# A change to a kernel

A Trainium2 kernel in Tile. Each change is traced through the code before it is run; then its result is given, and at the end why.

## The inputs

From the reference program:

~~~python
D_MODEL = 1024
BATCH = 1
SEQ = 512
DEPTH = 2
D_NSA = 512
D_LRU = 512
D_CONV = 512
D_MIX = D_NSA + D_LRU + D_CONV
HEAD_DIM = 64
N_HEADS = D_NSA // HEAD_DIM
N_KV = 2
N_REP = N_HEADS // N_KV
KV_W = N_KV * HEAD_DIM
L_CMP = 32
S_CMP = 16
CMP_HIDDEN = 256
L_SLC = 64
K_SEL = 16
WINDOW = 512
Q_BLOCK = 128
N_BRANCH = 3
ROPE_THETA = 10000.0
LRU_BLOCKS = 8
LRU_BLOCK_W = D_LRU // LRU_BLOCKS
LRU_CONV = 4
LRU_C = 8.0
CONV_K = 31
EPS = 1e-6
NEG = -1e30
FORCE = 1e4
COL_SIZES = (D_NSA, KV_W, KV_W, KV_W, KV_W, KV_W, KV_W, N_HEADS * N_BRANCH,
             D_NSA, D_LRU, D_LRU, D_CONV, D_CONV, D_CONV)
N_IN = D_NSA * 2 + KV_W * 6 + N_HEADS * N_BRANCH + D_LRU * 2 + D_CONV * 3
GRID_W = 64
MEM_LEN = 256
NEG_2 = -1e30
A_HEADS = 8
A_KV_HEADS = 2
B_HEADS = 8
B_KV_HEADS = 2
B_WINDOW = 128
C_HEADS = 8
C_Q_RANK = 256
C_KV_RANK = 128
C_NOPE = 64
C_ROPE = 32
C_V = 64
D_HEADS = 8
D_WIN_R = 8
D_WIN_C = 16
X_HEADS = 4
X_HEAD_DIM = 128
IN_AB = sum(AB_SIZES)
def setup_inputs(seed=0):
    out = dict(first_inputs(seed))
    for name, value in second_inputs(seed + 1).items():
        if name != "x":
            out[name + "_2"] = value
    return out
def setup_inputs(seed=0):
    import zlib
    import numpy as np
    out = dict(_drawn_inputs(seed))
    spreads = {}
    factors = {'norm_g': 3.485,
     'b_gate': 8.0,
     'cmp_pos': 8.0,
     'lru_b_a': 8.0,
     'lru_b_i': 8.0,
     'conv_dw_b': 3.587,
     'conv_ln_g': 6.511,
     'conv_ln_b': 7.163,
     'g_mix_2': 3.475,
     'g_qa_2': 8.0,
     'g_ka_2': 8.0,
     'sink_b_2': 64.0,
     'g_cq_2': 8.0,
     'g_ckv_2': 8.0,
     'rpb_d_2': 6.407,
     'g_xq_2': 7.287,
     'g_mem_2': 4.42}
    for name, (base, spread) in spreads.items():
        noise = np.random.default_rng([zlib.crc32(name.encode()), seed]).standard_normal(out[name].shape)
        drawn = base * np.exp(spread * noise) if base else spread * noise
        out[name] = __import__('jax').numpy.asarray(drawn.astype(out[name].dtype))
    for name, factor in factors.items():
        out[name] = (out[name] * factor).astype(out[name].dtype)
    return out
~~~

## The kernel

This version passes the check below. Parts that the changes do not touch are left out, as marked.

~~~python
from contextlib import ExitStack
import numpy as np
import concourse.bacc as _bacc
import concourse.bass as bass
import concourse.tile as tile
from concourse import mybir
from concourse.bass_utils import run_bass_kernel_spmd
F32 = mybir.dt.float32
F32R = mybir.dt.float32r
I32 = mybir.dt.int32
AF = mybir.ActivationFunctionType
ALU = mybir.AluOpType
AX = mybir.AxisListType.X
P = 128
T = 512
NQ = 4
D = 1024
KD = 8
EPS = 1e-6
BIG = 1e30
DEPTH = 2
FF = 2816
NF = FF // P
MEM = 256
CONV_K = 31
CPB = 8
FG = (6, 6, 5, 5)
FFN_ORDER = "pppspssddsssddssddddsdsdsddddssddddpdssdsddsdd"
KINDS = [c for c in FFN_ORDER if c in "ps"]
A_ = np.arange
def _r(a, n):
    return np.arange(a, a + n)
Q0, KC0, VC0, KS0, VS0, KW0, VW0, GL0, ZN0, UL0, ZL0, GA0, GB0, ZC0 = (
    0, 512, 640, 768, 896, 1024, 1152, 1280, 1304, 1816, 2328, 2840, 3352, 3864)
def _pair(base, j):
    return np.concatenate([_r(base + 64 * j, 64), _r(base + 64 * (4 + j), 64)])
def _blk(key, idx, rows, cols):
    return (key, idx, rows, cols)
def _cols_in1():
    order = []
    for c in range(4):
        order.append(("gb", c, _r(GB0 + P * c, P)))
        order.append(("ga", c, _r(GA0 + P * c, P)))
    for c in range(4):
        order.append(("ul", c, _r(UL0 + P * c, P)))
    return order
def plan():
    ph = {}
    def dense(name, key, idx, ncols, ktiles):
        ph[name] = [_blk(key, idx, kr, nc_) for nc_ in ncols for kr in ktiles]
    def kt(n):
        return [_r(P * k, P) for k in range(n)]
    pad24 = np.concatenate([_r(GL0, 24), -np.ones(P - 24, np.int64)])
    for l in range(DEPTH):
# ... lines 55 to 63 left out
        for kv in range(2):
            ph[f"c1{l}{kv}"] = [
                _blk("cmp_w1", (l, kv),
                     np.concatenate([_r(64 * a, 64), _r(64 * (a + 16), 64)]), _r(P * h, P))
                for h in range(2) for a in range(16)]
        ph[f"c2{l}"] = (
            [_blk("cmp_w2", (l, 0), kr, np.concatenate([_r(0, 64), _r(0, 64)])) for kr in kt(2)]
            + [_blk("cmp_w2", (l, 1), kr, np.concatenate([_r(0, 64), -np.ones(64, np.int64)]))
               for kr in kt(2)])
        ph[f"lru{l}"] = [("bd", key, l, c) for c in range(4) for key in ("lru_w_a", "lru_w_i")]
        dense(f"pw2{l}", "conv_w_pw2", (l,), [_r(P * n, P) for n in range(4)], kt(4))
        nsa_rows = [_pair(0, j) for j in range(4)]
        for nm, rows in (("oc", [_r(1024 + P * k, P) for k in range(4)]),
# ... lines 77 to 79 left out
    w = ("w_in_ab_2", (0,))
    dense("ab_a", *w, [_r(512, P)] + [_pair(0, j) for j in range(4)], kt(8))
    dense("ab_b", *w, [_r(768 + 512, P)] + [_pair(768, j) for j in range(4)], kt(8))
    ph["ab_v"] = [_blk(*w, kr, c) for kr in kt(8) for c in (_r(640, P), _r(1408, P))]
    for nm, b in (("oa", 0), ("ob", 512)):
        dense(nm, "w_out_ab_2", (0,), [_r(P * n, P) for n in range(8)],
              [_pair(b, j) for j in range(4)])
    w = ("w_in_cd_2", (0,))
    for p in range(4):
        dense(f"d{p}", *w, [_r(b + P * p, P) for b in (416, 928, 1440)], kt(8))
    padkr = np.concatenate([_r(384, 32), _r(384, 32), _r(384, 32), _r(384, 32)])
    dense("cin", *w, [_r(0, P), _r(P, P), _r(256, P), padkr], kt(8))
    dense("crope", "w_uq_2", (0,),
          [np.concatenate([_r(96 * (4 * g + j) + 64, 32) for j in range(4)]) for g in range(2)],
          kt(2))
    for p in range(4):
        a, b = 2 * p, 2 * p + 1
        ph[f"c{p}"] = (
            [_blk("w_uq_2", (0,), kr, np.concatenate([_r(96 * a, 64), _r(96 * b, 64)]))
             for kr in kt(2)]
            + [_blk("w_ukv_2", (0,), _r(0, P), np.concatenate([_r(P * a + o, 64), _r(P * b + o, 64)]))
               for o in (0, 64)])
    for nm, b in (("ocd_c", 0), ("ocd_d", 512)):
        dense(nm, "w_out_cd_2", (0,), [_r(P * n, P) for n in range(8)],
              [_r(b + P * k, P) for k in range(4)])
    for l in range(DEPTH):
        dense(f"xk{l}", "w_xkv_2", (l,), [_r(P * n, P) for n in range(4)], kt(8))
        ph[f"xv{l}"] = [_blk("w_xkv_2", (l,), kr, _r(512 + P * n, P)) for kr in kt(8) for n in range(4)]
        dense(f"xq{l}", "w_xq_2", (l,), [_r(P * n, P) for n in range(4)], kt(8))
        dense(f"xo{l}", "w_xo_2", (l,), [_r(P * n, P) for n in range(8)], kt(4))
        f0 = 0
        for g, n in enumerate(FG):
            for i in range(f0, f0 + n):
                gc, uc = _r(P * i, P), _r(FF + P * i, P)
                if KINDS[i] == "p":
                    dense(f"gu{l}_{i}", "w_gate_up_2", (l,), [gc, uc], kt(8))
                    continue
                ph[f"gu{l}_{i}"] = [
                    _blk("w_gate_up_2", (l,), _r(P * (4 * c + 2 * q + k), P), cols)
                    for c in range(2) for k, cols in ((0, gc), (1, gc), (1, uc), (0, uc)) for q in range(2)]
            dense(f"dn{l}{g}", "w_down_2", (l,), [_r(P * m, P) for m in range(8)],
                  [_r(P * (f0 + i), P) for i in range(n)])
            f0 += n
    return ph
PLAN = plan()
def chunk_size(name):
    return 6 if name.startswith("vg") else CPB
CHUNK0 = {}
_n = 0
for _k, _v in PLAN.items():
    CHUNK0[_k] = _n
    _n += -(-len(_v) // chunk_size(_k))
NCHUNK = _n
def pack_weights(a):
    ws = np.zeros((NCHUNK, P, CPB * P), np.float32)
    for name, blocks in PLAN.items():
        cs = chunk_size(name)
        for b, spec in enumerate(blocks):
            dst = ws[CHUNK0[name] + b // cs][:, (b % cs) * P:(b % cs + 1) * P]
            if spec[0] == "bd":
                _, key, l, c = spec
                dst[0:64, 0:64] = a[key][l, 2 * c]
                dst[64:128, 64:128] = a[key][l, 2 * c + 1]
                continue
            key, idx, rows, cols = spec
            w = a[key][idx]
# ... lines 146 to 149 left out
    def __init__(self):
        self.at = {}
        self.parts = []
        self.n = 0
    def add(self, name, arr):
        arr = np.asarray(arr)
        arr = arr.reshape(P, -1)
        self.at[name] = (self.n, arr.shape[1])
        self.parts.append(arr)
        self.n += arr.shape[1]
    def table(self):
        return np.ascontiguousarray(np.concatenate(self.parts, axis=1).astype(np.float32))
def _v(vec):
    return np.asarray(vec).reshape(-1, P).T
# ... lines 164 to 166 left out
        for nm in ("norm_g", "g_mix_2", "g_xq_2", "g_mem_2", "g_ffn_2"):
            c.add(f"{nm}{l}", _v(a[nm][l]))
        c.add(f"lcw{l}", np.asarray(a["lru_conv_w"][l]).reshape(4, 4, P).transpose(2, 1, 0))
        for nm in ("lru_conv_b", "lru_b_a", "lru_b_i", "lru_lam", "conv_dw_b", "conv_ln_g", "conv_ln_b"):
            c.add(f"{nm}{l}", _v(a[nm][l]))
        c.add(f"dww{l}", np.asarray(a["conv_dw_w"][l]).reshape(CONV_K, 4, P).transpose(2, 1, 0))
        for kv in range(2):
# ... lines 174 to 180 left out
    for nm in ("g_qa_2", "g_ka_2"):
# ... lines 182 to 194 left out
    for par in range(2):
# ... lines 196 to 224 left out
    def ang(pos, dim):
        inv = (10000.0 ** (-np.arange(0, dim, 2, dtype=np.float64) / dim)).astype(np.float32)
        return (pos.astype(np.float32)[:, None] * inv[None, :]).astype(np.float32)
# ... lines 228 to 238 left out
def three(q, k):
    return [(q[0], k[0]), (q[1], k[0]), (q[0], k[1])]
CONSTS = build_consts()
CONST_TABLE = CONSTS.table()
ROPE_TABLES = build_tables()
PCOLS = None
class Net:
    SLOTS = {"xh": 16, "a": 16, "d": 4, "n": 2, "z": 8, "c": 4, "p": 6}
    NPT = 6
    REV = ()
    XPRI, XN = 2000000, 4
    CROSS0 = "kNqkkqAqkkqAAAAAAA"
    CROSS1 = "kNkqqkqAqkkAAAAAAA"
    AB = "bbbbbAsAsAsrAssArArArrABooBBBooBBoBooomB"
    WPRI = 1000000
    RPRI = 900000
    NW = {"w": 6}
    CD_FIRST = "000iiii01rAA111B2rB2223CC333DD4D444"
    CD_SECOND = "65E565EoooF6oFG7G77oHooHm"
    CFG = {
        "b": dict(lay="msssstto", spare="msss", dense="ms", tok="ssss", stat="t", ahead=1, pv=-200, sc="vvvv", cp=0, low=-4000, wp=0),
        "a": dict(lay="msssstto", spare="msss", dense="ms", tok="ssss", stat="t", ahead=1, pv=-200, sc="vvvv", cp=0, low=-4000, wp=0),
        "x": dict(lay="mmssttoo", spare="mmss", dense="ms", tok="mmss", stat="t", ahead=1, pv=-200, sc="avav", cp=0, low=-4000, wp=0),
        "f": dict(lay="mmssttoo", spare="mmss", dense="ms", tok="mmoo", stat="o", ahead=1, pv=-200, sc="avav", cp=0, low=-4000, wp=0),
        "c": dict(lay="msssstto", spare="msss", dense="ms", tok="ssss", stat="t", ahead=1, pv=-200, sc="vvvv", cp=0, low=-4000, wp=0),
    }
    def __init__(self, tc, ctx, ap, pcols):
        self.tc, self.nc, self.ap, self.pc = tc, tc.nc, ap, pcols
        pool = lambda name, **k: ctx.enter_context(tc.tile_pool(name=name, **k))
        self.cp = pool("cp", bufs=1)
        self.sp = pool("sp", bufs=1)
        self.pp = None
        self.nchunk = self.nsplit = self.wp = 0
        self.held = []
        self.ncopy = 0
        self.twice = False
        self.late = None
        self.pins, self.last = "", {}
        self.mhl, self.rsm = [], None
        self.exps = []
        self.spare = []
        self.quiet, self.ndense = True, 0
    def f(self, tag, name, shape=(P, T), dt=F32):
        return self.sp.tile(list(shape), dt, name=name, tag=tag, bufs=self.SLOTS[tag])
    def r(self, tag, name, shape=(P, T)):
        return self.f(tag, name, shape, F32R)
    def pt(self, name, shape=(P, 2, T), dt=F32R):
        return self.sp.tile(list(shape), dt, name=name, tag="pt", bufs=self.NPT)
    def small(self, name, shape, dt=F32, bufs=4):
        return self.sp.tile(list(shape), dt, name=name, tag=f"sm_{name}", bufs=bufs)
    def lay(self, layout):
        if self.pp is not None:
            self.pp.__exit__(None, None, None)
        self.pp = self.tc.tile_pool(name="pp", bufs=1, space=bass.MemoryType.PSUM)
        self.pool, self.banks = self.pp.__enter__(), layout
        self.exps = []
    def enter(self, stage):
        self.c = self.CFG[stage]
        if self.c["lay"] != self.banks:
            self.lay(self.c["lay"])
    def ps(self, use):
        return self.pool.tile([P, T], F32, name=f"ps_{use}", tag=use, bufs=self.banks.count(use))
    def par(self, name, i=0, n=1):
        o, w = self.pc.at[name]
        t = self.params0 if o + i + n <= KD else self.params
        return t[:, o + i:o + i + n]
    def con(self, name, i=0, n=None):
        o, w = CONSTS.at[name]
        return self.consts[:, o + i:o + i + (w if n is None else n)]
    def mul(self, out, a, b, eng=None):
        (eng or self.nc.vector).tensor_tensor(out=out, in0=a, in1=b, op=ALU.mult)
    def add(self, out, a, b, eng=None):
        (eng or self.nc.vector).tensor_tensor(out=out, in0=a, in1=b, op=ALU.add)
    def sub(self, out, a, b, eng=None):
        (eng or self.nc.vector).tensor_tensor(out=out, in0=a, in1=b, op=ALU.subtract)
    def stt(self, out, a, s, b, op0=ALU.mult, op1=ALU.mult):
        self.nc.vector.scalar_tensor_tensor(out=out, in0=a, scalar=s, in1=b, op0=op0, op1=op1)
    def ts(self, out, a, s1, s2=None, op0=ALU.mult, op1=ALU.add):
        if s2 is None:
            self.nc.vector.tensor_scalar(out=out, in0=a, scalar1=s1, scalar2=None, op0=op0)
        else:
            self.nc.vector.tensor_scalar(out=out, in0=a, scalar1=s1, scalar2=s2, op0=op0, op1=op1)
    def act(self, out, in_, func, **k):
        return self.nc.scalar.activation(out, in_, func, **k)
    def run_of(self, fns, after=None):
        first = last = fns[0]()
        if after is not None:
            self.tc.add_manual_dep(
                first.ins, after.ins.name,
                mybir.DependencyInfo(mybir.DependencyClass.Sync, mybir.DependencyReason.DATA), reason="run_of")
        with self.tc.high_priority(offset=self.RPRI), self.tc.issue_after(first.ins):
            for fn in fns[1:]:
                last = fn()
        return last
    def split(self, hi, lo, src, scale=None):
        if scale is None:
            self.nc.scalar.copy(hi, src)
            self.sub(lo, src, hi.bitcast(F32))
        else:
            self.act(hi, src, AF.Copy, scale=scale)
            self.stt(lo, src, scale, hi.bitcast(F32), op1=ALU.subtract)
    def hl(self, tag, src, name="h"):
        h, l = self.r(tag, name + "h"), self.r(tag, name + "l")
        self.split(h, l, src)
        return h, l
    def mm3(self, out, a, b, first, last):
        (ah, al), (bh, bl) = a, b
        mm = self.nc.tensor.matmul
        mm(out, ah, bh, start=first, stop=False)
        mm(out, ah, bl, start=False, stop=False)
        return mm(out, al, bh, start=False, stop=last)
    def weights(self, name, raw=False, keep=0):
        cs = chunk_size(name)
        nb = len(PLAN[name])
        nc = self.nc
        for c in range(-(-nb // cs)):
            n = min(cs, nb - c * cs) * P
            self.nchunk += 1
            with self.tc.high_priority(offset=self.WPRI * (4 if self.nchunk == 1 else 1)):
                w = lambda nm, dt, tag: self.sp.tile([P, CPB * P], dt, name=nm, tag=tag, bufs=self.NW[tag])
                wr = w("wr", F32, "w")
                nc.sync.dma_start(out=wr[:, :n], in_=self.ap["ws"][CHUNK0[name] + c][:, :n])
                if not raw:
                    if c < keep:
                        wh, wl = (self.pt(nm, [P, CPB * P]) for nm in ("wkh", "wkl"))
                    else:
                        wh, wl = w("wh", F32R, "w"), w("wl", F32R, "w")
                    nc.scalar.copy(wh[:, :n], wr[:, :n])
                    self.nsplit += 1
                    g = self.nsplit % 4 < self.wp
                    self.sub(wl[:, :n], wr[:, :n], wh[:, :n].bitcast(F32), nc.gpsimd if g else None)
            for b in range(n // P):
                yield wr[:, b * P:(b + 1) * P] if raw else (wh, wl, b * P)
    def wblk(self, w, n=P):
        wh, wl, o = next(w)
        return wh[:, o:o + n], wl[:, o:o + n]
    def dense_tile(self, w, rhs):
        self.ndense += 1
        tags = self.c["dense"] if self.quiet else "m"
        ps = self.ps(self.spare.pop(0) if self.spare else tags[self.ndense % len(tags)])[:, :rhs[0][0].shape[-1]]
        for k, b in enumerate(rhs):
            last = self.mm3(ps, self.wblk(w), b, k == 0, k == len(rhs) - 1)
        if self.late is not None:
            late, self.late = self.late, None
            with self.tc.issue_after(last.ins):
                late()
        return ps
    def tok_major(self, name, xhl, ncol, nblk, evac, tokens=T, after=None):
        w = self.weights(name)
        nt = tokens // P
        tags = self.c["tok"]
        pss = [self.ps(tags[i])[:, :ncol] for i in range(nt)]
        mm = self.nc.tensor.matmul
        for k, (h, l) in enumerate(xhl):
            wh, wl, o = next(w)
            for _ in range(nblk - 1):
                next(w)
            bh, bl = wh[:, o:o + ncol], wl[:, o:o + ncol]
            last = k == len(xhl) - 1
            for i in range(nt):
                sl = slice(i * P, (i + 1) * P)
                mm(pss[i], h[:, sl], bh, start=k == 0, stop=False)
                mm(pss[i], h[:, sl], bl, start=False, stop=False)
                mm(pss[i], l[:, sl], bh, start=False, stop=last)
        for i in range(nt):
            evac(i, pss[i])
# ... lines 405 to 432 left out
    def row_stats(self, srcs, ntok=T):
        n = ntok // P
        ps = self.ps(self.c["stat"])
        for c in range(n):
            for i, src in enumerate(srcs):
                self.nc.tensor.matmul(ps[:, c:c + 1], src[:, c * P:(c + 1) * P], self.con("ones"),
                                      start=i == 0, stop=i == len(srcs) - 1)
        return ps[:, :n]
    def bcast(self, cols, n):
        ps = self.ps(self.c["stat"])
        for c in range(n):
            self.nc.tensor.matmul(ps[:, c * P:(c + 1) * P], cols[:, c:c + 1].to_broadcast([P, P]),
                                  self.con("ident"), start=True, stop=True)
        return ps[:, :n * P]
    def sumsq(self, tiles, ntok=T, eng=None):
        acc, n = None, len(tiles)
        for i, x in enumerate(tiles):
            s = self.f("n", "sq")[:, :ntok]
            self.act(s, x, AF.Square)
            if acc is None:
                acc = s
            elif i < n - 1 or eng is None:
                self.add(acc, acc, s, eng or self.nc.gpsimd)
        return [acc, s] if eng is not None else [acc]
    def rb_tile(self, rs, n):
        rb = self.sp.tile([P, T], F32, name="rb", tag="rb", bufs=2)[:, :n * P]
        self.nc.scalar.copy(rb, self.bcast(rs, n))
        return rb
    def rstd(self, sq, width, ntok=T, eng=None):
        n = ntok // P
        m, rs = (self.small(f"{nm}{n}", [P, n]) for nm in ("m", "rs"))
        self.ts(m, self.row_stats(sq, ntok), 1.0 / width, EPS)
        self.rsqrt(rs, m, n, eng)
        return rs, self.rb_tile(rs, n)
    def norm(self, gname):
        sq = self.sumsq(self.X)
        out = self.normed(lambda k: self.par(gname, k))
        def late():
            self.rs, self.RB = self.rstd(sq, D)
        self.late = late
        self.spare = list(self.c["spare"])
        return out
    def normed(self, g):
        out = []
        for k in range(KD):
            h, l = self.r("xh", "xh"), self.r("xh", "xl")
            self.split(h, l, self.X[k], g(k))
            out.append((h, l))
        return out
# ... lines 482 to 517 left out
        self.spare = list(self.c["spare"])
        return out
    def residual_tiles(self, name, rhs):
        w = self.weights(name)
        for n in range(KD):
            assert len(rhs) * KD == len(PLAN[name])
            ps = self.dense_tile(w, rhs)
            self.add(self.X[n], ps, self.X[n])
            yield
    def residual(self, name, rhs):
        for _ in self.residual_tiles(name, rhs):
            pass
# ... lines 530 to 554 left out
    def rope_swap(self, src, half=32):
        sw = self.f("d", "rs_")
        for b in range(P // half):
            o = b ^ 1
            self.nc.scalar.dma_start(out=sw[half * b:half * b + half], in_=src[half * o:half * o + half])
        return sw
    def rope_apply(self, src, sw, tab):
        c, s = tab
        self.mul(src, src, c)
        self.mul(sw, sw, s)
        self.add(src, src, sw, self.nc.gpsimd if self.c is self.CFG["b"] else None)
        return src
    def rope(self, src, tab, half=32):
        return self.rope_apply(src, self.rope_swap(src, half), tab)
# ... lines 569 to 582 left out
        for _ in range(4):
# ... lines 584 to 592 left out
        self.act(cos, ab, AF.Sin, scale=-1.0, bias=self.con("halfpi"))
# ... lines 594 to 597 left out
    def tab_tiles(self):
        return [self.sp.tile([P, T], F32, name=f"tab{i}", tag="tab", bufs=2) for i in range(2)]
    def load_tab(self, i):
        ts = self.tab_tiles()
        for j, t in enumerate(ts):
            self.nc.sync.dma_start(out=t, in_=self.ap["tables"][2 * i + j])
        return ts
    def silu_tiles(self, name, xhl, out):
        w = self.weights(name)
        for c in range(4):
            ps = self.dense_tile(w, xhl)
            z = self.f("z", "z")
            self.stt(z, ps, 0.5, self.RB)
            th = self.f("d", "zt")
            self.act(th, z, AF.Tanh)
            self.stt(z, th, 1.0, z, op0=ALU.add)
            out.append(z)
            yield
    def attn(self, heads, jr, start, stop, M, done=None, mask=None, gate=None, sink=None, order=(0, 2), pre=None):
        nc = self.nc
        nh = len(heads)
        self.quiet = False
        for pr in order:
            ii = (pr, pr + 1)
            mn, sm, sc = (self.small(nm, [P, nh, 2]) for nm in ("mn", "sm", "sc"))
            pt = {}
            ws = [(jr(i)[1] - jr(i)[0] + 1) * P for i in ii]
            np_ = len(heads[0][0])
            shared = nh > 1 and sum(ws) <= T
            run = []
            for a, i in enumerate(ii):
                j0, j1 = jr(i)
                w = ws[a]
                if a == 0 or not shared:
                    banks = [self.ps("s") for _ in heads]
                    o = 0
                ss = [bank[:, o:o + w] for bank in banks]
                o += w
                sl, ks = slice(i * P, (i + 1) * P), slice(j0 * P, (j1 + 1) * P)
                for n in range(np_):
                    for s, hd in list(zip(ss, heads))[::-1]:
                        q, k = hd[0][n]
                        run.append(lambda s=s, q=q, k=k, n=n, sl=sl, ks=ks: nc.tensor.matmul(
                            s, q[:, sl], k[:, ks], start=n == 0, stop=n == np_ - 1))
                pt[a] = ss
                if shared and a == 0:
                    continue
                freed = len(self.exps) + nh - 1 - self.banks.count("s")
                self.last["p"] = self.run_of(run, self.exps[freed] if nh > 1 and freed >= 0 else None)
                run = []
                for n, hd in enumerate(heads):
                    for c in range(2) if shared else (a,):
                        s, m = pt[c][n], mn[:, n, c:c + 1]
                        if mask is not None:
                            self.last["v"] = nc.vector.tensor_tensor_reduce(
                                out=s, in0=s, in1=mask(n, ii[c]), scale=1.0,
                                scalar=3e38 if hd[3] is None else hd[3], op0=ALU.add, op1=ALU.min, accum_out=m)
                        else:
                            self.last["v"] = nc.vector.tensor_reduce(out=m, in_=s, op=ALU.min, axis=AX)
                        p = self.f("p", "p")[:, :ws[c]]
                        e = self.act(p, s, AF.Exp, scale=-1.0, bias=m, accum_out=sm[:, n, c:c + 1])
                        pt[n, c] = p
                    self.exps.append(e)
            if sink is not None:
                es = self.small("es", [P, nh, 2])
                self.add(es, mn, sink)
                self.act(es, es, AF.Exp)
                self.add(sm, sm, es)
            nc.vector.reciprocal(out=sc, in_=sm)
            if gate is not None:
                self.mul(sc, sc, gate(pr))
            ends = (start and pr == order[0], stop and pr == order[1])
            step = [pre] if pre and pr == order[0] else []
            step += [lambda ii=ii, pt=pt, sc=sc, ends=ends: self.attn_back(heads, ii, pt, sc, jr, *ends)]
            self.held.append(step + ([done] if done and pr == order[1] else []))
            self.run_held(self.c["ahead"])
            yield
    def run_held(self, ahead=0):
        while len(self.held) > ahead:
            for fn in self.held.pop(0):
                fn()
        self.quiet = self.quiet or not self.held
    def attn_back(self, heads, ii, pt, sc, jr, start, stop):
        nc, pr = self.nc, ii[0]
        pts = []
# ... lines 683 to 717 left out
    def outs(self):
        box = []
        def pre():
            box.append(self.ps("o"))
            return box[0]
        return box, pre, lambda r: (lambda: box[0][r])
    def out_to(self, ys, box):
        def done():
            y = (self.r("z", "yh"), self.r("z", "yl"))
            self.split(y[0], y[1], box[0])
            ys.append(y)
        return done
    FIRST = "/UU4cGUpGGUKGkGKZZ/gZGkZkBkQ|AkOOkGGOk/NOAAQkkQAQVM"
    SECOND = "NTQTATACA/NAMAACCCTTNTATQA/TTM|MATAATATTA3"
    def block1(self, l):
        xhl = self.norm(f"norm_g{l}")
        z = {k: [] for k in ("zl", "zn", "zc")}
        steps = {"U": self.lru_front(l, xhl), "G": self.conv_front(l, xhl), "K": self.compress(l, xhl),
                 "B": self.lru_back(l, z["zl"]), "T": self.conv_tail(l, z["zc"])}
        for key, nm in (("Z", "zl"), ("N", "zn"), ("C", "zc")):
# ... lines 738 to 743 left out
        for ch in self.FIRST + self.SECOND:
# ... lines 745 to 757 left out
    def pinned(self, gen):
        with ExitStack() as ctx:
            for e in self.pins:
                if e in self.last:
                    ctx.enter_context(self.tc.issue_after(self.last[e].ins))
            next(gen, None)
    def conv_front(self, l, xhl):
        nc, par = self.nc, self.par
        w = self.weights(f"glu{l}")
        self.ys = []
        for c in range(4):
# ... lines 769 to 775 left out
            up = self.sp.tile([P, 544], F32, name="up", tag="up", bufs=3)
# ... lines 777 to 789 left out
        nc, par, ys = self.nc, self.par, self.ys
# ... lines 791 to 801 left out
        _, rb = self.rstd(self.sumsq(ys, eng=nc.vector), 512)
# ... lines 803 to 825 left out
    def halves(self, name, rhs):
        for n, _ in enumerate(self.residual_tiles(name, rhs)):
            if n % 2:
                yield
    def lru_front(self, l, xhl):
        nc, par = self.nc, self.par
        w = self.weights(f"ul{l}")
        xcs = []
        for c in range(4):
            ps = self.dense_tile(w, xhl)
            up = self.sp.tile([P, 516], F32, name="lup", tag="lup", bufs=1)
# ... lines 837 to 867 left out
        for m2, _, _ in self.lru:
# ... lines 869 to 883 left out
    def lru_consts(self):
        nc, ts, mul = self.nc, self.ts, self.mul
        mk = lambda n: self.cp.tile([P, 8], F32, name=n)
# ... lines 887 to 912 left out
        nc, par = self.nc, self.par
        w = self.weights(f"kcvc{l}")
        t2s = []
        for kv in range(2):
# ... lines 917 to 935 left out
        for kv in range(2):
# ... lines 937 to 956 left out
        ps = self.ps("t")[:, :64]
# ... lines 958 to 978 left out
    def nsa(self, l, xhl, zn):
        nc, par = self.nc, self.par
        w = self.weights(f"qk{l}")
        kk, q = {}, []
        for nm in "sw":
# ... lines 984 to 995 left out
        gates = self.small("gates", [P, NQ, 24], bufs=1)
        def evac(i, ps):
            rs = self.rs[:, i:i + 1]
            for n, nm in enumerate("sw"):
                self.act(v[nm][:, i, :], ps[:, n * P:(n + 1) * P], AF.Copy, scale=rs)
            g = gates[:, i, :]
            self.stt(g, ps[:, 256:280], rs, par(f"bg{l}", 0, 24), op1=ALU.add)
            self.act(g, g, AF.Tanh, scale=0.5)
            self.ts(g, g, 0.5, 0.5)
# ... lines 1005 to 1036 left out
        def out(j, box):
            self.mul(zn[j], box[0], zn[j])
            mixed.append(self.hl("a", zn[j], "mn"))
        for j in range(4):
            box, take, row = self.outs()
            def first(j=j, take=take):
                self.mm3(take(), tuple(x[:, j % 2] for x in vc), (pch[:, j // 2, :], pcl[:, j // 2, :]), True, False)
            for n, nm in enumerate("sw"):
# ... lines 1045 to 1073 left out
    def mixer_ab(self):
        nc, par = self.nc, self.par
        xhl = self.norm_twice("final_g", "g_mix_20") if self.twice else self.norm("g_mix_20")
# ... lines 1077 to 1084 left out
        v = [self.f("c", "abv", (P, 2, 256)) for _ in range(2)]
        def evac(i, ps):
            self.act(v[i // 2][:, i % 2, :], ps, AF.Copy, scale=self.rs[:, i:i + 1])
        rs = self.head_rms(us)
# ... lines 1089 to 1105 left out
        def b_dense():
            w = self.weights("ab_b")
            for j in range(5):
                ps = self.dense_tile(w, xhl)
                ub.append(self.f("a", "bu"))
                self.stt(ub[j], ps, -1.0 if j == 0 else 0.125, self.RB)
                yield
        def b_swap():
            for j in range(5):
                sw.append(self.rope_swap(ub[j]))
                yield
        def b_rope():
            for j in range(5):
                with self.tc.issue_after(self.last["v"].ins):
                    qb.append(self.hl("xh", self.rope_apply(ub[j], sw[j], tab1), "q"))
                yield
        nsink = self.small("nsink", [P, 8], bufs=1)
        self.ts(nsink, par("sink", 0, 8), -1.0)
        band = self.con("band")
        def band_mask(i):
            return band[:, P if i == 0 else 0:256 if i == 3 else 384]
        def branch(br, q, k, ys):
            for j in range(4):
                box, take, row = self.outs()
                hs = []
                for g in range(2):
                    h = 4 * g + j
                    rows = slice(64 * g, 64 * g + 64)
                    cs = slice(128 * br + 64 * g, 128 * br + 64 * g + 64)
                    hs.append((three(tuple(x[rows] for x in q[j]), tuple(x[rows] for x in k)),
                               lambda jj, cs=cs: v[jj // 2][:, jj % 2, cs],
                               row(rows), nsink[:, h:h + 1] if br else None))
                if br == 0:
                    yield from self.attn(hs, lambda i: (0, 3), True, True, 64, self.out_to(ys, box), pre=take)
                else:
                    sink = par("sink", 0, 8)[:, j::4].unsqueeze(2).to_broadcast([P, 2, 2])
                    yield from self.attn(hs, lambda i: (max(0, i - 1), min(3, i + 1)), True, True, 64,
                                         self.out_to(ys, box), pre=take, mask=lambda n, i: band_mask(i), sink=sink)
        steps = {"b": b_dense(), "s": b_swap(), "r": b_rope(), "A": branch(0, qa, ka, ya),
                 "o": self.residual_tiles("oa", ya)}
        for ch in self.AB:
            if ch == "B" and "B" not in steps:
                self.run_held()
                steps["B"] = branch(1, qb[1:], qb[0], yb)
            if ch == "m":
                self.memory(0)
            else:
                next(steps[ch], None)
        self.run_held()
        for _ in steps["o"]:
            pass
        if self.rsm is None:
            self.memory(0)
        self.enter("x")
        self.residual("ob", yb)
    def feat_norm(self, us, gname, width, tag):
        _, rb = self.rstd(self.sumsq(us), width)
        out = []
        for k, u in enumerate(us):
            self.stt(u, u, self.par(gname, k), rb)
            out.append(self.hl(tag, u, "c"))
        return out
    def to_tok(self, src, v):
        pt = self.ps("t")
        for c in range(NQ):
            self.nc.tensor.transpose(pt[:, c * P:(c + 1) * P], src[:, c * P:(c + 1) * P], self.con("ident"))
        self.nc.scalar.copy(v.rearrange("p n q -> p (n q)"), pt)
    def mixer_cd(self):
        nc, par = self.nc, self.par
        xhl = self.norm("g_mix_21")
        full = lambda i: (0, 3)
        scale = float(96 ** -0.5)
        def c_in():
            w = self.weights("cin")
            for j in range(4):
                ps = self.dense_tile(w, xhl)
                u = self.f("c", "cu")
                self.stt(u, ps, -1.0 if j == 3 else 1.0, self.RB)
                us.append(u)
                yield
        def d_proj(p, out):
            w = self.weights(f"d{p}")
            uu = []
            for s in (0.125, -1.0, 1.0):
# ... lines 1190 to 1225 left out
        def c_proj(p, out):
            w = self.weights(f"c{p}")
            fs = []
            for which in range(2):
                ps = self.dense_tile(w, cq if which == 0 else ckv)
                pair = []
                for g in range(2):
                    h = 2 * p + g
                    rows = slice(64 * g, 64 * g + 64)
                    rrow = slice(64, 96) if g == 0 else slice(32, 64)
                    zrow = slice(96, 128) if g == 0 else slice(0, 32)
                    hr = slice(32 * (h % 4), 32 * (h % 4) + 32)
                    f = self.f("d", "cf")
                    self.act(f[rows], ps[rows], AF.Copy, scale=scale if which == 0 else -1.0)
                    nc.gpsimd.memset(f[zrow], 0.0)
                    nc.scalar.dma_start(out=f[rrow], in_=rot[0 if which else 1 + h // 4][hr])
                    pair.append(self.hl("xh", f, "qk"))
                fs.append(pair)
                yield
            ps = self.dense_tile(w, ckv)
            vf = self.f("d", "cvf")
            nc.scalar.copy(vf, ps)
            v = self.f("a", "cv", (P, NQ, P))
            self.to_tok(vf, v)
            out.extend((*fs, v))
            yield
        def c_attn(p, fq, fk, v):
            box, take, row = self.outs()
            hs = []
            for g in range(2):
                rows = slice(64 * g, 64 * g + 64)
                hs.append((three(fq[g], fk[g]), lambda jj, rows=rows: v[:, jj, rows], row(rows), None))
            yield from self.attn(hs, full, True, True, 64, self.out_to(yc, box), pre=take)
        us, cq, ckv, rot, ys, yc = ([] for _ in range(6))
        dq, cqkv = [[] for _ in range(4)], [[] for _ in range(4)]
        steps = {"i": c_in(), "r": c_prep(), "o": self.residual_tiles("ocd_d", ys)}
        for p in range(4):
            steps["0123"[p]], steps["ABCD"[p]] = d_proj(p, dq[p]), d_attn(p, dq[p])
            steps["4567"[p]] = c_proj(p, cqkv[p])
        self.last = {}
        for ch in self.CD_FIRST:
            if ch in "|/":
                self.pins = "p" if ch == "|" else ""
            elif ch in "ABCD":
                next(steps[ch], None)
            else:
                self.pinned(steps[ch])
        self.run_held()
        for p in range(4):
            steps["EFGH"[p]] = c_attn(p, *cqkv[p]) if cqkv[p] else None
        for ch in self.CD_SECOND:
            if ch == "m":
                self.memory(1)
                continue
            i = "EFGH".find(ch)
            if i >= 0 and steps[ch] is None:
                steps[ch] = c_attn(i, *cqkv[i])
            if ch in "|/":
                self.pins = "p" if ch == "|" else ""
            elif i >= 0:
                next(steps[ch], None)
            else:
                self.pinned(steps[ch])
        self.pins = ""
        for ch in "Ho":
            for _ in steps[ch]:
                pass
        self.run_held()
        if not self.mhl:
            self.memory(1)
        self.enter("x")
        self.residual("ocd_c", yc)
    def memory(self, l):
        nc, par = self.nc, self.par
        ms = []
        for i in range(KD // 2):
            m = self.f("d", "mem", (P, 2, MEM))
            nc.sync.dma_start(out=m, in_=self.ap["mem"][:, 2 * i:2 * i + 2])
            ms += [m[:, k, :] for k in range(2)]
            if i % 2 == 0:
                mh, ml = self.pt("mh", [P, 4, MEM]), self.pt("ml", [P, 4, MEM])
            for k in (2 * i, 2 * i + 1):
                self.split(mh[:, k % 4, :], ml[:, k % 4, :], ms[k], par(f"g_mem_2{l}", k))
                self.mhl.append((mh[:, k % 4, :], ml[:, k % 4, :]))
            if self.rsm is None:
                if i == 0:
                    acc = self.f("n", "msq", (P, 2, MEM))
                    self.act(acc, m, AF.Square)
                else:
                    sq = self.f("n", "msq", (P, 2, MEM))
                    self.act(sq, m, AF.Square)
                    self.add(acc, acc, sq, nc.gpsimd)
        if self.rsm is None:
            self.rsm = self.cp.tile([P, 2], F32, name="rsm")
            self.RBm = self.cp.tile([P, MEM], F32, name="RBm")
            m = self.small("m2", [P, 2])
            ps = self.ps(self.c["stat"])
            for c in range(2):
                for e in range(2):
                    nc.tensor.matmul(ps[:, c:c + 1], acc[:, e, c * P:(c + 1) * P], self.con("ones"),
                                     start=e == 0, stop=e == 1)
            self.ts(m, ps[:, :2], 1.0 / D, EPS)
            self.rsqrt(self.rsm, m, 2)
            nc.scalar.copy(self.RBm, self.bcast(self.rsm, 2))
    def memory_kv(self, l, kt, vt):
        if not self.mhl:
            self.memory(l)
        mhl, self.mhl = self.mhl, []
        w = self.weights(f"xk{l}")
        self.spare = list(self.c["spare"])
        for h in range(4):
            if h % 2 == 0:
                kh_, kl_ = self.r("a", "xkh", (P, 2, MEM)), self.r("a", "xkl", (P, 2, MEM))
            ps = self.dense_tile(w, mhl)
            f = self.f("d", "xkf")[:, :MEM]
            self.stt(f, ps, -1.0, self.RBm)
            self.split(kh_[:, h % 2, :], kl_[:, h % 2, :], f)
            kt.append((kh_[:, h % 2, :], kl_[:, h % 2, :]))
            yield
        def evac(i, ps):
            a = self.f("a", "xv")
            self.act(a, ps, AF.Copy, scale=self.rsm[:, i:i + 1])
            vt.append(a)
        self.tok_major(f"xv{l}", mhl, T, 4, evac, MEM)
        yield
    def cross(self, l):
        kt, vt, xhl, ys, qs = [], [], [], [], []
        def q_tiles():
            w = self.weights(f"xq{l}")
            for h in range(4):
                ps = self.dense_tile(w, xhl)
                f = self.f("d", "xqf")
                self.stt(f, ps, float(P ** -0.5), self.RB)
                qs.append(self.hl("a", f, "q"))
                yield
        def heads():
            for h in range(4):
                box, take, row = self.outs()
                cs = slice(P * h, P * h + P)
                yield from self.attn([(three(qs[h], kt[h]), lambda jj, cs=cs: vt[jj][:, cs], row(slice(0, P)), None)],
                                     lambda i: (0, 1), True, True, P, self.out_to(ys, box), pre=take)
        steps = {"k": self.memory_kv(l, kt, vt), "q": q_tiles(), "A": heads()}
        for ch in (self.CROSS0, self.CROSS1)[l]:
            if ch == "N":
                xhl += self.norm(f"g_xq_2{l}")
            else:
                next(steps[ch], None)
        self.run_held()
        self.residual(f"xo{l}", ys)
    def gate_up(self, name, xhl, _):
        w = self.weights(name)
        pg = self.dense_tile(w, xhl)
        z, th, u = (self.f("d", nm) for nm in ("fg", "ft", "fu"))
        self.stt(z, pg, 0.5, self.RB)
        self.act(th, z, AF.Tanh)
        self.stt(z, th, 1.0, z, op0=ALU.add)
        pu = self.dense_tile(w, xhl)
        self.mul(u, pu, self.RB)
        self.mul(z, z, u)
        return z, u
    def halves_combined(self, gname):
        h = T // 2
        slots = iter([("c", T)] * 4 + [("p", T)] * 6 + [("up", 544)] * 3 + [("lup", 516)] + [("tab", T)] * 2)
        bufs = dict(self.SLOTS, up=3, lup=1, tab=2)
        out = []
        for q in range(KD // 2):
# ... lines 1392 to 1394 left out
            self.sub(ta[:, :h], x1[:, h:], x1[:, :h])
            self.act(ta[:, :h], ta[:, :h], AF.Copy, scale=g1)
            self.stt(ta[:, h:], x2[:, h:], g2, ta[:, :h], op1=ALU.subtract)
            self.act(tb[:, :h], x1[:, h:], AF.Copy, scale=g1)
            self.stt(tb[:, :h], x2[:, h:], g2, tb[:, :h], op1=ALU.subtract)
            self.stt(tb[:, h:], x2[:, :h], g2, ta[:, h:], op1=ALU.subtract)
            ts = []
            for t in (ta, tb):
                parts = []
                for nm in ("th", "tl"):
                    tag, n = next(slots)
                    parts.append(self.sp.tile([P, n], F32R, name=nm, tag=tag, bufs=bufs[tag])[:, :T])
                self.split(*parts, t)
                ts += [tuple(x[:, e * h:e * h + h] for x in parts) for e in range(2)]
            out.append(ts)
        return out
    def gate_up7(self, name, xhl, ts):
        nc, h, q = self.nc, T // 2, 2 * P
        px, py, pz, pv = (self.ps(t) for t in "msto")
        p1, p2, p3, p4, p5, p7, p6 = px[:, :h], px[:, h:], py[:, :h], py[:, h:], pz[:, :h], pz[:, h:], pv[:, :h]
        ends = (p2, p3, p7, p6)
        begun = {}
        def product(out, bank, w, o, b, first, last):
            a = tuple(x[:, o:o + P] for x in w)
            if first and bank in begun:
                with self.tc.issue_after(begun[bank].ins):
                    self.mm3(out, a, b, False, last)
            else:
                m = nc.tensor.matmul(out, a[0], b[0], start=first, stop=False)
                if first:
                    begun[bank] = m
                nc.tensor.matmul(out, a[0], b[1], start=False, stop=False)
                nc.tensor.matmul(out, a[1], b[0], start=False, stop=last)
        for c in range(2):
            self.nchunk += 1
            with self.tc.high_priority(offset=self.WPRI):
                wr, sm = (self.pt(nm, [P, CPB * P], F32) for nm in ("wr7", "ws7"))
                nc.sync.dma_start(out=wr, in_=self.ap["ws"][CHUNK0[name] + c])
                wah, wal, wsh, wsl = (self.sp.tile([P, CPB * P], F32R, name=nm, tag="w", bufs=self.NW["w"])
# ... lines 1434 to 1471 left out
        xhl = self.norm(f"g_ffn_2{l}")
# ... lines 1473 to 1475 left out
        for ch in FFN_ORDER:
# ... lines 1477 to 1499 left out
    def setup(self):
# ... lines 1501 to 1503 left out
        self.X = [self.cp.tile([P, T], F32, name=f"X{k}") for k in range(KD)]
        self.params = self.cp.tile([P, self.pc.n], F32, name="params")
        self.params0 = self.cp.tile([P, KD], F32, name="params0")
        self.consts = self.cp.tile([P, CONSTS.n], F32, name="consts")
# ... lines 1508 to 1541 left out
def pack_inputs(a):
    pc = build_params(a)
    x = np.ascontiguousarray(a["x"][0].T.reshape(KD, P, T))
    mem = np.ascontiguousarray(a["mem_2"][0].T.reshape(KD, P, MEM).transpose(1, 0, 2))
    pos = np.ascontiguousarray(np.repeat(a["positions"].reshape(1, T), P, axis=0))
    arrs = {
        "x": x, "mem": mem, "positions": pos, "ws": pack_weights(a), "params": pc.table(),
        "consts": CONST_TABLE, "tables": ROPE_TABLES, "strips": build_strips(a),
    }
    return pc, arrs
def build_program(pc, arrs, stages=None):
    nc = _bacc.Bacc("TRN2", target_bir_lowering=False, num_devices=1)
    ap = {n: nc.dram_tensor(n, v.shape, mybir.dt.from_np(v.dtype), kind="ExternalInput").ap()
          for n, v in arrs.items()}
    out = nc.dram_tensor("out_0_dram", (KD, P, T), F32, kind="ExternalOutput").ap()
    with tile.TileContext(nc, schedule_with_timeline_sim=True) as tc, ExitStack() as ctx:
        Net(tc, ctx, ap, pc).build(out, stages)
    return nc
def kernel(**inputs):
    a = {n: np.asarray(v) for n, v in inputs.items()}
    pc, arrs = pack_inputs(a)
    nc = build_program(pc, arrs)
    if not nc.is_finalized():
        nc.finalize()
    r = run_bass_kernel_spmd(nc, [arrs], core_ids=[0])
    o = np.asarray(r.results[0]["out_0_dram"])
    return np.ascontiguousarray(o.reshape(D, T).T.reshape(1, T, D))
~~~

## The check

Each version is built for the chip and then run in the instruction-level simulator with its race detector on. The run must end, and the outputs must be finite and agree with the reference within bounds. A version can fail by a data race, a semaphore race, a deadlock, NaN or inf, wrong values, a read of memory that it has not written, or a refusal by the build. The simulator fills memory that was never written with NaN and refuses most reads of bytes that still belong to an earlier tile. Tile gives a tile its slot at its first write; tiles of one tag take their slots in the order in which the code first writes them, while other ready work may be reordered; a deadlock over slots is found when the kernel is built.

## Change 1, to the kernel above

~~~diff
--- before.py
+++ after.py
@@ -104,7 +104,8 @@
               [_r(b + P * k, P) for k in range(4)])
     for l in range(DEPTH):
         dense(f"xk{l}", "w_xkv_2", (l,), [_r(P * n, P) for n in range(4)], kt(8))
-        ph[f"xv{l}"] = [_blk("w_xkv_2", (l,), kr, _r(512 + P * n, P)) for kr in kt(8) for n in range(4)]
+        ph[f"xv{l}"] = [_blk("w_xkv_2", (l,), kr, _r(512 + P * (2 * e + n), P))
+                        for e in range(2) for kr in kt(8) for n in range(2)]
         dense(f"xq{l}", "w_xq_2", (l,), [_r(P * n, P) for n in range(4)], kt(8))
         dense(f"xo{l}", "w_xo_2", (l,), [_r(P * n, P) for n in range(8)], kt(4))
         f0 = 0
@@ -247,9 +248,9 @@
     NPT = 6
     REV = ()
     XPRI, XN = 2000000, 4
-    CROSS0 = "kNqkkqAqkkqAAAAAAA"
+    CROSS0 = "NqqqqAAAAAAAA"
     CROSS1 = "kNkqqkqAqkkAAAAAAA"
-    AB = "bbbbbAsAsAsrAssArArArrABooBBBooBBoBooomB"
+    AB = "bbbbAAsAsmAbkkkAskAkskAsrrrrArBooBBBooBBoBooooB"
     WPRI = 1000000
     RPRI = 900000
     NW = {"w": 6}
@@ -275,6 +276,7 @@
         self.late = None
         self.pins, self.last = "", {}
         self.mhl, self.rsm = [], None
+        self.kv = None
         self.exps = []
         self.spare = []
         self.quiet, self.ndense = True, 0
@@ -293,9 +295,14 @@
         self.pool, self.banks = self.pp.__enter__(), layout
         self.exps = []
     def enter(self, stage):
+        self.wp = 0
         self.c = self.CFG[stage]
         if self.c["lay"] != self.banks:
             self.lay(self.c["lay"])
+    def split_by(self, ch):
+        if ch in ")[(":
+            self.wp = 2 * ")[(".index(ch)
+        return ch in ")[("
     def ps(self, use):
         return self.pool.tile([P, T], F32, name=f"ps_{use}", tag=use, bufs=self.banks.count(use))
     def par(self, name, i=0, n=1):
@@ -1144,11 +1151,16 @@
         steps = {"b": b_dense(), "s": b_swap(), "r": b_rope(), "A": branch(0, qa, ka, ya),
                  "o": self.residual_tiles("oa", ya)}
         for ch in self.AB:
+            if self.split_by(ch):
+                continue
             if ch == "B" and "B" not in steps:
                 self.run_held()
                 steps["B"] = branch(1, qb[1:], qb[0], yb)
             if ch == "m":
                 self.memory(0)
+                self.kv = self.new_kv(0)
+            elif ch == "k":
+                next(self.kv[2])
             else:
                 next(steps[ch], None)
         self.run_held()
@@ -1264,6 +1276,8 @@
             steps["4567"[p]] = c_proj(p, cqkv[p])
         self.last = {}
         for ch in self.CD_FIRST:
+            if self.split_by(ch):
+                continue
             if ch in "|/":
                 self.pins = "p" if ch == "|" else ""
             elif ch in "ABCD":
@@ -1274,6 +1288,8 @@
         for p in range(4):
             steps["EFGH"[p]] = c_attn(p, *cqkv[p]) if cqkv[p] else None
         for ch in self.CD_SECOND:
+            if self.split_by(ch):
+                continue
             if ch == "m":
                 self.memory(1)
                 continue
@@ -1302,11 +1318,14 @@
             m = self.f("d", "mem", (P, 2, MEM))
             nc.sync.dma_start(out=m, in_=self.ap["mem"][:, 2 * i:2 * i + 2])
             ms += [m[:, k, :] for k in range(2)]
-            if i % 2 == 0:
+            if l == 0:
+                mh, ml = (self.r("xh", nm, (P, 2, MEM)) for nm in ("mh", "ml"))
+            elif i % 2 == 0:
                 mh, ml = self.pt("mh", [P, 4, MEM]), self.pt("ml", [P, 4, MEM])
             for k in (2 * i, 2 * i + 1):
-                self.split(mh[:, k % 4, :], ml[:, k % 4, :], ms[k], par(f"g_mem_2{l}", k))
-                self.mhl.append((mh[:, k % 4, :], ml[:, k % 4, :]))
+                e = k % (4 if l else 2)
+                self.split(mh[:, e, :], ml[:, e, :], ms[k], par(f"g_mem_2{l}", k))
+                self.mhl.append((mh[:, e, :], ml[:, e, :]))
             if self.rsm is None:
                 if i == 0:
                     acc = self.f("n", "msq", (P, 2, MEM))
@@ -1330,11 +1349,17 @@
     def memory_kv(self, l, kt, vt):
         if not self.mhl:
             self.memory(l)
+        assert len(self.mhl) == KD
         mhl, self.mhl = self.mhl, []
         w = self.weights(f"xk{l}")
-        self.spare = list(self.c["spare"])
+        if self.quiet:
+            self.spare = list(self.c["spare"])
         for h in range(4):
-            if h % 2 == 0:
+            if h % 2 == 0 and l == 0:
+                kh_, kl_ = (self.sp.tile([P, n], F32R, name=nm, tag=tag, bufs=b)[:, :T].rearrange("p (e m) -> p e m", e=2)
+                            for nm, tag, n, b in (("xkh", "up", 544, 3),
+                                                  ("xkl", "lup", 516, 1) if h else ("xkl", "up", 544, 3)))
+            elif h % 2 == 0:
                 kh_, kl_ = self.r("a", "xkh", (P, 2, MEM)), self.r("a", "xkl", (P, 2, MEM))
             ps = self.dense_tile(w, mhl)
             f = self.f("d", "xkf")[:, :MEM]
@@ -1342,14 +1367,36 @@
             self.split(kh_[:, h % 2, :], kl_[:, h % 2, :], f)
             kt.append((kh_[:, h % 2, :], kl_[:, h % 2, :]))
             yield
-        def evac(i, ps):
-            a = self.f("a", "xv")
-            self.act(a, ps, AF.Copy, scale=self.rsm[:, i:i + 1])
-            vt.append(a)
-        self.tok_major(f"xv{l}", mhl, T, 4, evac, MEM)
-        yield
+        vt += [self.f("a" if l else "c", "xv") for _ in range(2)]
+        w = self.weights(f"xv{l}")
+        mm = self.nc.tensor.matmul
+        for e in range(2):
+            ps = self.ps("m")
+            first = None
+            for k, (h, lo) in enumerate(mhl):
+                wh, wl, o = next(w)
+                next(w)
+                bh, bl = wh[:, o:o + MEM], wl[:, o:o + MEM]
+                for i in range(2):
+                    sl, out = slice(i * P, i * P + P), ps[:, i * MEM:(i + 1) * MEM]
+                    with ExitStack() as ctx:
+                        if k == 0 and i:
+                            ctx.enter_context(self.tc.issue_after(first.ins))
+                        x = mm(out, h[:, sl], bh, start=k == 0 and i == 0, stop=False)
+                        first = first or x
+                        mm(out, h[:, sl], bl, start=False, stop=False)
+                        mm(out, lo[:, sl], bh, start=False, stop=k == KD - 1 and i == 1)
+            for i in range(2):
+                self.act(vt[i][:, e * MEM:(e + 1) * MEM], ps[:, i * MEM:(i + 1) * MEM], AF.Copy,
+                         scale=self.rsm[:, i:i + 1])
+            yield
+    def new_kv(self, l):
+        kt, vt = [], []
+        return kt, vt, self.memory_kv(l, kt, vt)
     def cross(self, l):
-        kt, vt, xhl, ys, qs = [], [], [], [], []
+        xhl, ys, qs = [], [], []
+        kt, vt, kv = self.kv if self.kv else self.new_kv(l)
+        self.kv = None
         def q_tiles():
             w = self.weights(f"xq{l}")
             for h in range(4):
@@ -1364,13 +1411,14 @@
                 cs = slice(P * h, P * h + P)
                 yield from self.attn([(three(qs[h], kt[h]), lambda jj, cs=cs: vt[jj][:, cs], row(slice(0, P)), None)],
                                      lambda i: (0, 1), True, True, P, self.out_to(ys, box), pre=take)
-        steps = {"k": self.memory_kv(l, kt, vt), "q": q_tiles(), "A": heads()}
+        steps = {"k": kv, "q": q_tiles(), "A": heads()}
         for ch in (self.CROSS0, self.CROSS1)[l]:
             if ch == "N":
                 xhl += self.norm(f"g_xq_2{l}")
             else:
                 next(steps[ch], None)
         self.run_held()
+        assert len(kt) == 4 and len(vt) == 2
         self.residual(f"xo{l}", ys)
     def gate_up(self, name, xhl, _):
         w = self.weights(name)
~~~

### Trace

1. The diff, in order.
   - `plan`: `xv{l}` is reordered to column half e, then row tile, then n in range(2). It still holds 32 blocks in 4 chunks, for both l.
   - `CROSS0` loses its k letters. `AB` gains six k and an earlier m. `CROSS1` is not altered.
   - `self.kv` is added; `enter` zeroes `self.wp`; `split_by` handles bracket letters.
   - `mixer_ab`: m also makes `self.kv`, and k calls `next(self.kv[2])` with no default. `mixer_cd` gets the `split_by` tests.
   - `memory`: for l == 0, mh/ml go to tag xh, four pairs of (P,2,256). For l == 1 they stay in pt.
   - `memory_kv`: xkh/xkl for l == 0 go to up/lup, and vt to tag c. xv becomes two steps through bank "m", each with its own yield.
   - `cross` takes `self.kv` or `new_kv(l)`, and asserts `len(kt) == 4 and len(vt) == 2`.

2. Weight order. For each e and k the code does `wh, wl, o = next(w)` then `next(w)`.
   - e=0,k=0: blocks 0,1, o=0, columns 512..767 of the matrix.
   - e=0,k=3: blocks 6,7, o=768, slice 768:1024, inside the chunk.
   - e=1,k=7: blocks 30,31 in chunk 3, o=768, columns 768..1023.

   Each pair stays in one chunk and matches `vt[i][:, e * MEM:(e + 1) * MEM]`. The packing agrees with the reader.

3. The shared PSUM bank. `ps` is one 2 KiB bank, and i=0 and i=1 take columns 0:256 and 256:512. Does i=1 lose or inherit data?
   - Only k=0,i=0 has `start=True`. The Trainium skill's PSUM page says that such a matmul clears the bits of the whole bank in the quadrants it writes.
   - i=1 at k=0 has start False, so it overwrites where the bits are clear, then accumulates.
   - `issue_after(first.ins)` keeps its three matmuls behind the clearing one on TensorE, and that page says matmuls complete in program order.
   - stop comes only at k=7,i=1; the same page says `last_mm` has no observable effect.

   The sums are sound.

4. Letters of `AB`: `bbbbAAsAsmAbkkkAskAkskAsrrrrArBooBBBooBBoBooooB`.
   - b: 4+1 = 5. s: 5. r: 4+1 = 5. A: 2+1+1+1+1+1+1 = 8. B: 1+3+2+1+1 = 8. k: 3+1+1+1 = 6.
   - `memory_kv` yields 4 times in the h loop and 2 times in the e loop, 6 in all. The six bare `next` calls all land on a yield, so no StopIteration, and both halves of vt are written for l = 0.

5. Tag xh in AB. All 16 slots hold `xhl`, and m precedes the fifth b, which still reads it. Is this a slot cycle?
   - The mh write waits for the fifth b's matmuls.
   - Those need the fifth `ab_b` chunk and bank "m". Neither comes from memory's work: no w tile is asked for between the fourth and fifth b, and memory's PSUM is in "t".
   - Ready work may be reordered, so they can go ahead. Then mh/ml take 8 slots.
   - The r steps ask for 10 more, and some wait for the last k's matmuls, which come earlier in the code.

   No cycle appears.

6. Tag d, 4 slots. s, s hold two; the mem tiles and the xkf tiles pass through the others. The fifth s comes before the first r, so sw[4] waits for sw[0]. Its last reader is the add in `rope_apply`, which depends on ub[0], tab1 and the last reduction, none of them on sw[4]. It may be scheduled first, so the wait has a way out under the stated reordering.

7. Tags up, lup and c. h=0 takes two up; h=2 takes one up and one lup: 3 and 1, exactly the bufs. c holds two abv and two xv = 4 slots. The lines of `mixer_ab` left out may use more; that cannot be checked. The tiles are [P,544] and [P,516] cut to 512 and viewed as (2,256), which fits.

8. Layer 0 in `cross`: `NqqqqAAAAAAAA` has 4 q and 8 A. kt holds 4 and vt 2, both complete from step 4.

9. Layer 1. `self.kv` is None, so `new_kv(1)` builds a fresh generator; `mixer_cd` calls only `self.memory(1)`. The generator is advanced only by k in `CROSS1 = "kNkqqkqAqkkAAAAAAA"`. Does it run to the end?
   - Letters: k,N,k,q,q,k,q,A,q,k,k, then seven A. The k letters stand at 1, 3, 6, 10, 11: five.
   - Trips 1 to 4 stop at the yields of h=0..3.
   - Trip 5 runs `vt += [...]`, the weights and e=0, writes `vt[i][:, 0:256]`, and stops at that loop's yield.
   - e=1 needs a sixth `next`. There is none: after the loop come `run_held`, the assert and the residual, and nothing drains the steps.

   Before the change, the whole xv work came before the fifth yield, so five were enough. The matmuls and ACTIVATEs of e=1 are never issued for l = 1.

10. Who reads the missing half? `heads()` uses `cs = slice(P * h, P * h + P)` with `vt[jj][:, cs]`. h=0,1 read columns 0:256, which are written. h=2 reads 256:384 and h=3 reads 384:512 of both tiles. The consumer is in `attn_back`, partly left out, but that lambda is the value operand it is handed. The assert does not help, because `vt` is extended before the e loop and already has length 2. The tiles are in tag a, whose slots earlier tiles have used, so those bytes still belong to an earlier tile.

11. Weighing. The slot waits of steps 5 and 6 are possible hazards only and have a way out by reordering. The missing sixth step of layer 1 is certain on every schedule, raises no Python error, and leaves half of each value tile unwritten before heads 2 and 3 read it. The simulator should refuse that read before any value is compared. The forecast is a read of memory not written by this tile.

Verdict before the run: it reads memory that it has not written, or goes out of bounds (chance of passing: 3 in 100).

### Result

The version read memory that it had not written, or went out of bounds.

~~~text
RuntimeError: Attempt to read data for sbuf tensor xv_17063 (id: 2551) accessed memory that's potentially conflicting with
  - ch_14561 (line 284, 
~~~

## Trying a fix

Step 9 found it and step 10 named the readers: `xv_17063` is a layer-1 value tile, and `ch_14561`, to which the printed "line 284" belongs before the cut, is the earlier tile. `CROSS1` must supply a sixth `k`, before the second `A` runs the first held `attn_back`.

~~~diff
--- before.py
+++ after.py
@@ -250,5 +250,5 @@
     XPRI, XN = 2000000, 4
     CROSS0 = "NqqqqAAAAAAAA"
-    CROSS1 = "kNkqqkqAqkkAAAAAAA"
+    CROSS1 = "kNkqqkqAqkkkAAAAAAA"
     AB = "bbbbAAsAsmAbkkkAskAkskAsrrrrArBooBBBooBBoBooooB"
     WPRI = 1000000
~~~

Six `k` letters now match six yields, so both column halves of `vt` are written before any `attn_back` reads them. The counts of four `q` and eight `A` stay. The second half takes one more `m` bank of two and chunks 2 and 3 of the weights through tag `w`, as the first half does; tag `a` gets no new tile. A slot cycle or a wrong value that the refused read hid remains possible, but looks unlikely. Chance of passing: 90 in 100.

The patched version passed the check.

The run confirms that the sixth `k` is enough for the check; it was not run on a chip. The patch cures the fault, orders nothing beyond the missing step and gives up no part of the change. The try's "before the second `A`" is stricter than needed: heads 0 and 1 read only columns 0:256, and head 2's first `attn_back` runs at the sixth `A`. That later placing was not run.

## Why change 1 failed

A generator runs only as far as its `next` calls take it, and work behind a yield that is never passed is never issued. This is how the printed generators work. Before the change the whole `tok_major` call stood ahead of the fifth yield, so five `k` were enough.

By the code, a chip would be harmed too: two of the four heads of layer 1 would use stale values. Not run on a chip.

The trace in hindsight. The forecast was right. Steps 9 and 10 decided it, and both hold.

Step 10 rested on the partly left-out `attn_back` for the actual read, and inferred that tag a's slots were used before; the message confirms an earlier owner. Step 7 left the other users of tag c open. That doubt of step 7, the shared bank of step 3 and the slot waits of steps 5 and 6 are settled for this check by the patched version, which keeps those lines; nothing is settled for the chip.

To carry over. When a change adds a yield to a generator advanced by letters of a schedule string, count the letters, and any loop that drains the generator, against the yields in every string that drives it, for each layer, and see that the steps that write a tile come before its readers. An assert on list length does not show that the listed tiles were filled.
